# A change to a kernel

A Trainium2 kernel in Tile. Each change is traced through the code before it is run; then its result is given, and at the end why.

## The inputs

From the reference program:

~~~python
D_MODEL = 1024
BATCH = 1
SEQ = 1024
DEPTH = 2
HEAD_DIM = 64
A_HEADS = 4
A_WIDTH = A_HEADS * HEAD_DIM
DILATED_PATTERNS = ((128, 1), (512, 4), (2048, 16))
ALIBI_MAX_EXP = 8.0
B_HEADS = 6
B_Q_RANK = 256
B_KV_RANK = 128
B_NOPE = 64
B_ROPE = 32
B_V = 64
B_QK = B_NOPE + B_ROPE
B_WIDTH = B_HEADS * B_V
C_HEADS = 6
C_KV_HEADS = 2
C_WIDTH = C_HEADS * HEAD_DIM
C_KV_WIDTH = C_KV_HEADS * HEAD_DIM
MIX_WIDTH = A_WIDTH + B_WIDTH + C_WIDTH
GRID_W = 64
ROPE_THETA = 10000.0
Q_BLOCK = 128
NORM_EPS = 1e-6
MASK_VALUE = -1e30
IN_SPLITS = (A_WIDTH, A_WIDTH, A_WIDTH, A_WIDTH,
             B_Q_RANK, B_KV_RANK, B_ROPE, B_WIDTH,
             C_WIDTH, C_KV_WIDTH, C_KV_WIDTH, C_WIDTH)
IN_COLS = sum(IN_SPLITS)
kernel_name = 'hybrid_dilated_mla_axial_gqa_encoder'
_drawn_inputs = setup_inputs
def setup_inputs(seed: int = 0) -> dict:
    key = jax.random.key(seed)
    ks = jax.random.split(key, 16)
    def nrm(k, shape, scale):
        return jax.random.normal(k, shape, jnp.float32) * scale
    def gain(k, shape):
        return 1.0 + 0.02 * jax.random.normal(k, shape, jnp.float32)
    return {
        'x': jax.random.normal(ks[0], (BATCH, SEQ, D_MODEL), jnp.float32),
        'norm_g': gain(ks[1], (DEPTH, D_MODEL)),
        'w_in': nrm(ks[2], (DEPTH, D_MODEL, IN_COLS), D_MODEL ** -0.5),
        'a_q_norm_g': gain(ks[3], (DEPTH, HEAD_DIM)),
        'a_k_norm_g': gain(ks[4], (DEPTH, HEAD_DIM)),
        'b_q_lat_norm_g': gain(ks[5], (DEPTH, B_Q_RANK)),
        'b_kv_lat_norm_g': gain(ks[6], (DEPTH, B_KV_RANK)),
        'w_b_q_up': nrm(ks[7], (DEPTH, B_Q_RANK, B_HEADS * B_QK), B_Q_RANK ** -0.5),
        'w_b_kv_up': nrm(ks[8], (DEPTH, B_KV_RANK, B_HEADS * (B_NOPE + B_V)), B_KV_RANK ** -0.5),
        'b_q_norm_g': gain(ks[9], (DEPTH, B_QK)),
        'b_k_norm_g': gain(ks[10], (DEPTH, B_QK)),
        'c_q_norm_g': gain(ks[11], (DEPTH, HEAD_DIM)),
        'c_k_norm_g': gain(ks[12], (DEPTH, HEAD_DIM)),
        'w_out': nrm(ks[13], (DEPTH, MIX_WIDTH, D_MODEL), MIX_WIDTH ** -0.5),
    }
def setup_inputs(seed=0):
    import zlib
    import numpy as np
    out = dict(_drawn_inputs(seed))
    spreads = {}
    factors = {'norm_g': 8.0,
     'a_q_norm_g': 8.0,
     'a_k_norm_g': 8.0,
     'b_q_lat_norm_g': 8.0,
     'b_kv_lat_norm_g': 8.0,
     'b_q_norm_g': 8.0,
     'b_k_norm_g': 8.0,
     'c_q_norm_g': 8.0,
     'c_k_norm_g': 8.0}
    for name, (base, spread) in spreads.items():
        noise = np.random.default_rng([zlib.crc32(name.encode()), seed]).standard_normal(out[name].shape)
        drawn = base * np.exp(spread * noise) if base else spread * noise
        out[name] = jnp.asarray(drawn.astype(out[name].dtype))
    for name, factor in factors.items():
        out[name] = (out[name] * factor).astype(out[name].dtype)
    return out
~~~

## The kernel

This version passes the check below. Parts that the changes do not touch are left out, as marked.

~~~python
import math
from contextlib import ExitStack
import concourse.bass as bass
import concourse.tile as tile
from concourse import mybir
from concourse._compat import with_exitstack
F32 = mybir.dt.float32
F32R = mybir.dt.float32r
I32 = mybir.dt.int32
AF = mybir.ActivationFunctionType
ALU = mybir.AluOpType
AX = mybir.AxisListType
P = 128
SEQ = 1024
NCH = SEQ // P
DEPTH = 2
EPS = 1e-6
RSQRT_SEED = 0x5F3759DF
LAT = 416
BQK = 96
AH, BH, CH = 4, 6, 6
N_U = 30
@with_exitstack
def hybrid_encoder(
    ctx: ExitStack,
# ... lines 26 to 30 left out
):
    nc = tc.nc
    V, G, A, T = nc.vector, nc.gpsimd, nc.scalar, nc.tensor
    cp = ctx.enter_context(tc.tile_pool(name="consts", bufs=1))
    sp = ctx.enter_context(tc.tile_pool(name="work", bufs=1))
    pp = ctx.enter_context(tc.tile_pool(name="psum", bufs=2, space=bass.MemoryType.PSUM))
    dp = ctx.enter_context(tc.tile_pool(name="scratch", bufs=1, space=bass.MemoryType.DRAM))
    ctx.enter_context(tc.manual_schedule())
    uid = [0]
    def nm(s):
        uid[0] += 1
        return f"{s}_{uid[0]}"
    def U(dt=F32, shape=(P, SEQ)):
        return sp.tile(list(shape), dt, tag="U", name=nm("u"), bufs=N_U)
    def QB(dt=F32, shape=(P, 1152)):
        return sp.tile(list(shape), dt, tag="QB", name=nm("qb"), bufs=8)
    def H(dt=F32, shape=(P, 512)):
        return sp.tile(list(shape), dt, tag="H", name=nm("h"), bufs=4)
    def WR(dt=F32, shape=(P, 512)):
        return sp.tile(list(shape), dt, tag="Wr", name=nm("wr"), bufs=3)
    def WH(shape=(P, 512)):
        return sp.tile(list(shape), F32R, tag="Wh", name=nm("wh"), bufs=4)
    def WL(shape=(P, 512)):
        return sp.tile(list(shape), F32R, tag="Wl", name=nm("wl"), bufs=4)
    def SM(n, tag="sm", bufs=1, dt=F32):
        return sp.tile([P, n], dt, tag=tag, name=nm(tag), bufs=bufs)
    def PS():
        return pp.tile([P, 1024], F32, tag="S", name=nm("S"), bufs=2)
    def PT():
        return pp.tile([P, 512], F32, tag="T", name=nm("T"), bufs=4)
    def PA():
        return pp.tile([P, 512], F32, tag="T", name=nm("acc"), bufs=4)
    def f32(ap):
        return ap.bitcast(F32)
    ident = cp.tile([P, P], F32, name="ident")
    nc.sync.dma_start(ident, ident_in)
    ones = cp.tile([P, P], F32, name="ones")
    V.memset(ones, 1.0)
    cosc = cp.tile([P, NCH, 64], F32, name="cosc")
    sinc = cp.tile([P, NCH, 64], F32, name="sinc")
    cosb = cp.tile([P, NCH, 32], F32, name="cosb")
    sinb = cp.tile([P, NCH, 32], F32, name="sinb")
    def load_tables():
        nc.sync.dma_start(cosb, cosb_in)
        nc.sync.dma_start(sinb, sinb_in)
        nc.sync.dma_start(cosc, cosc_in)
        nc.sync.dma_start(sinc, sinc_in)
    def rsqrt(x, n, tag):
        y = SM(n, tag + "y", 2)
        a = SM(n, tag + "a", 1)
        yi, xi = y.bitcast(I32), x.bitcast(I32)
        V.tensor_scalar(yi, xi, 1, None, ALU.logical_shift_right)
        V.tensor_scalar(yi, yi, -1, RSQRT_SEED, ALU.mult, ALU.add)
        for _ in range(3):
            V.tensor_tensor(a, y, y, ALU.mult)
            V.scalar_tensor_tensor(a, a, -0.5, x, ALU.mult, ALU.mult)
            V.scalar_tensor_tensor(y, a, 1.5, y, ALU.add, ALU.mult)
        return y
    def head_factors(ss, reps, n, r, r2, tag):
        m = NCH * reps
        t = SM(m, tag + "t", 1)
        if r is None:
            V.tensor_scalar(t, ss, 1.0 / n, EPS, ALU.mult, ALU.add)
            return rsqrt(t, m, tag)
        tv = t.rearrange("p (c h) -> p c h", h=reps)
        V.tensor_tensor(tv, ss.rearrange("p (c h) -> p c h", h=reps),
                        r2.unsqueeze(2).to_broadcast([P, NCH, reps]), ALU.mult)
        V.tensor_scalar(t, t, 1.0 / n, EPS, ALU.mult, ALU.add)
        y = rsqrt(t, m, tag)
        yv = y.rearrange("p (c h) -> p c h", h=reps)
        V.tensor_tensor(yv, yv, r.unsqueeze(2).to_broadcast([P, NCH, reps]), ALU.mult)
        return y
    flip = [0]
    def split(raw, hi, lo, eng=None):
        A.activation(hi, raw, AF.Copy)
        if eng is None:
            flip[0] ^= 1
            eng = V if flip[0] else G
        eng.tensor_tensor(lo, raw, f32(hi), ALU.subtract)
    class Stream:
        def __init__(self):
            self.todo, self.ready = [], []
        def add(self, src, shape, wide=False):
            self.todo.append((src, shape, wide))
        def fetch(self, depth):
# ... lines 116 to 130 left out
        def hold(self):
            self.todo.append(None)
        def go_on(self):
            assert self.todo.pop(0) is None
        def next(self, depth=3):
            self.fetch(1)
            piece = self.ready.pop(0)
            self.fetch(depth)
            return piece
    ws = Stream()
    def x_prepare(k, x32, g_sb, xh, xl, ss):
        hi, lo = U(F32R), U(F32R)
        A.activation(hi, x32, AF.Copy, scale=g_sb[:, k:k + 1])
        V.scalar_tensor_tensor(lo, x32, g_sb[:, k:k + 1], f32(hi), ALU.mult, ALU.subtract)
        xh.append(hi)
        xl.append(lo)
        if k == 0:
            A.activation(ss, x32, AF.Square)
        else:
            sq = QB()[:, :SEQ]
            A.activation(sq, x32, AF.Square)
            G.tensor_tensor(ss, ss, sq, ALU.add)
    def banks8():
        t0, t1, a0, a1 = PT(), PT(), PA(), PA()
        s0, s1 = PS(), PS()
        return [t0, t1, a0, a1, s0[:, :512], s0[:, 512:], s1[:, :512], s1[:, 512:]]
    def project(n, xh, xl, before=None, depth=3):
        bk = banks8()
        for k in range(8):
            if before is not None:
                before(k)
            wh, wl = ws.next(depth)
            for c in range(NCH):
                o = bk[c][:, :n]
                s = slice(c * P, (c + 1) * P)
                T.matmul(o, xh[k][:, s], wh, start=(k == 0), stop=False)
                T.matmul(o, xl[k][:, s], wh, start=False, stop=False)
                T.matmul(o, xh[k][:, s], wl, start=False, stop=(k == 7))
        return bk
    x_scr = dp.tile([SEQ, SEQ], F32, name="x_scr")
    def load_gains(l):
        g = {}
        g["x"] = sp.tile([P, 8], F32, tag="gx", name=nm("gx"), bufs=2)
        nc.sync.dma_start(g["x"], norm_g[l])
        return g
    def load_gains2(l, g):
        g["lat"] = sp.tile([P, 3], F32, tag="glat", name=nm("glat"), bufs=1)
        nc.sync.dma_start(g["lat"], lat_g[l])
        ga = sp.tile([P, 2], F32, tag="ga", name=nm("ga"), bufs=1)
        for half in range(2):
            nc.sync.dma_start(ga[64 * half:64 * half + 64, :], a_g[l].rearrange("t d -> d t"))
        gaq = sp.tile([P, 1], F32, tag="gaq", name=nm("gaq"), bufs=1)
        V.tensor_scalar(gaq, ga[:, 0:1], 0.125, None, ALU.mult)
        g["aq"], g["ak"] = gaq, ga[:, 1:2]
        gb = sp.tile([P, 2], F32, tag="gb", name=nm("gb"), bufs=1)
        V.memset(gb, 1.0)
        nc.sync.dma_start(gb[0:64, :], b_g[l, :, 0:64].rearrange("t d -> d t"))
        gbq = sp.tile([P, 1], F32, tag="gbq", name=nm("gbq"), bufs=1)
        V.tensor_scalar(gbq, gb[:, 0:1], BQK ** -0.5, None, ALU.mult)
        g["bq"], g["bk"] = gbq, gb[:, 1:2]
        gpe = sp.tile([P, 2, 32], F32, tag="gpe", name=nm("gpe"), bufs=1)
# ... lines 192 to 195 left out
        gc = sp.tile([P, 8, 64], F32, tag="gc", name=nm("gc"), bufs=1)
        V.tensor_scalar(gc[:, 0:6, :], gc2[:, 0:1, :].to_broadcast([P, 6, 64]), 0.125, None, ALU.mult)
        V.tensor_copy(gc[:, 6:8, :], gc2[:, 1:2, :].to_broadcast([P, 2, 64]))
        g["c"] = gc
    state = {}
    stores = []
    def later(f):
        stores.append(f)
    def flush(keep=2):
        while len(stores) > keep:
            stores.pop(0)()
    def layer(l, xh, xl, ss, g, bg_x):
        qa = dp.tile([SEQ, 768], F32, name=nm("qa"))
        qc = dp.tile([SEQ, 640], F32, name=nm("qc"))
        va = dp.tile([SEQ, AH, P], F32, name=nm("va"))
        vc = dp.tile([SEQ, 2, P], F32, name=nm("vc"))
        vb = dp.tile([SEQ, BH, P], F32, name=nm("vb"))
        gates = dp.tile([8, P, SEQ], F32, name=nm("gates"))
        stats2 = dp.tile([AH, 2, SEQ], F32, name=nm("stats2"))
        scale2 = dp.tile([AH, SEQ], F32, name=nm("scale2"))
        bk = project(LAT, xh, xl, bg_x)
        rawl = []
        ssq = SM(NCH, "ssq")
        sskv = SM(NCH, "sskv")
        for c in range(NCH):
            if c % 2 == 0:
                rawl.append(U(F32, (P, 2, LAT)))
            A.activation(rawl[-1][:, c % 2, :], bk[c][:, :LAT], AF.Copy)
        if l == 0:
            load_tables()
        load_gains2(l, g)
        ps = PT()
        for c in range(NCH):
            T.matmul(ps[:, c:c + 1], ss[:, c * P:(c + 1) * P], ones[:, 0:1], start=True, stop=True)
# ... lines 230 to 245 left out
        kpe = sp.tile([P, NCH, 32], F32, tag="kpe", name=nm("kpe"), bufs=1)
# ... lines 247 to 260 left out
        def v_evac(c):
            vt = QB(F32R)[:, :768].rearrange("p (h e) -> p h e", e=P)
            src = bkv[c][:, :384].rearrange("p (h d) -> p h d", d=64)
            A.activation(vt[:, :, 0:64], src, AF.Copy, scale=r[:, c:c + 1])
            V.scalar_tensor_tensor(vt[:, :, 64:128], src, r[:, c:c + 1], f32(vt[:, :, 0:64]), ALU.mult, ALU.subtract)
            later(lambda: nc.sync.dma_start(va[c * P:(c + 1) * P], f32(vt[:, 0:4, :])))
            later(lambda: nc.sync.dma_start(vc[c * P:(c + 1) * P], f32(vt[:, 4:6, :])))
# ... lines 268 to 287 left out
        for half in range(2):
# ... lines 289 to 307 left out
        for c in range(NCH):
            s = slice(c * P, (c + 1) * P)
            pk, pv = PT(), PA()
            for o, w in ((pk[:, :384], slice(0, 384)), (pv[:, :384], slice(384, 768))):
                T.matmul(o, lat_h[2][:, s], kvh[:, w], start=True, stop=False)
                T.matmul(o, lat_l[2][:, s], kvh[:, w], start=False, stop=False)
                T.matmul(o, lat_h[2][:, s], kvl[:, w], start=False, stop=True)
            kv3 = kraw[c // 2][:, c % 2, :].rearrange("p (h d) -> p h d", d=BQK)
            A.activation(kv3[:, :, 0:64], pk[:, :384].rearrange("p (h d) -> p h d", d=64), AF.Copy)
            V.tensor_copy(kv3[:, :, 64:96], kpe[:, c:c + 1, :].to_broadcast([P, BH, 32]))
            pv3 = pv[:, :384].rearrange("p (h d) -> p h d", d=64)
            vt = U(F32R)[:, :768].rearrange("p (h e) -> p h e", e=P)
            A.activation(vt[:, :, 0:64], pv3, AF.Copy)
            V.tensor_tensor(vt[:, :, 64:128], pv3, f32(vt[:, :, 0:64]), ALU.subtract)
            later(lambda c=c, vt=vt: nc.sync.dma_start(vb[c * P:(c + 1) * P], f32(vt)))
        tasks = []
        credit = [0.0]
        def run(us):
            credit[0] += us
            while tasks and credit[0] >= tasks[0][0]:
                flush()
                cost, f = tasks.pop(0)
                credit[0] -= cost
                f()
        def task(cost, f):
            tasks.append((cost, f))
        ssb = SM(2 * NCH * BH, "ssb")
        ssb4 = ssb.rearrange("p (t c h) -> p t c h", t=2, h=BH)
        bf = {}
        def b_stat(t, c):
            raw = (qraw, kraw)[t][c // 2][:, c % 2, :]
            sq = U()[:, :576]
            A.activation(sq, raw, AF.Square)
            V.tensor_reduce(ssb4[:, t, c, :], sq.rearrange("p (h d) -> p h d", d=BQK), op=ALU.add, axis=AX.X)
        def b_factor():
            t = SM(2 * NCH * BH, "bt")
            V.tensor_scalar(t, ssb, 1.0 / BQK, EPS, ALU.mult, ALU.add)
            bf["f"] = rsqrt(t, 2 * NCH * BH, "fb").rearrange("p (t c h) -> p t c h", t=2, h=BH)
        def b_norm(t, j):
            raw = (qraw, kraw)[t][j]
            v = raw.rearrange("p c (h d) -> p (c h) d", d=BQK)
            f = bf["f"][:, t, 2 * j:2 * j + 2, :].rearrange("p c h -> p (c h)")
            (G if t else V).tensor_tensor(v, v, f.unsqueeze(2).to_broadcast([P, 2 * BH, BQK]), ALU.mult)
        def b_rope(t, j):
            raw = (qraw, kraw)[t][j]
# ... lines 353 to 367 left out
        for t in (0, 1):
            for c in range(NCH):
                task(0.8, lambda t=t, c=c: b_stat(t, c))
        task(2.7, b_factor)
        for t in (0, 1):
            for j in range(4):
                task(1.3, lambda t=t, j=j: b_norm(t, j))
        for t in (0, 1):
            for j in range(4):
                task(2.5, lambda t=t, j=j: b_rope(t, j))
        def evac_raw(bk):
            tiles = []
            for c in range(NCH):
                if c % 2 == 0:
                    tiles.append(U(F32, (P, 2, 512)))
                A.activation(tiles[-1][:, c % 2, :], bk[c], AF.Copy)
            return tiles
        def hd_stat(raw, dst, j):
            sq = U()
            A.activation(sq, raw[j].rearrange("p c n -> p (c n)"), AF.Square)
            V.tensor_reduce(dst[:, 16 * j:16 * j + 16], sq.rearrange("p (h d) -> p h d", d=64), op=ALU.add, axis=AX.X)
        craw = evac_raw(project(512, xh, xl, lambda k: run(3.0)))
        ssc = SM(64, "ssa")
        cf = {}
        def c_factor():
            cf["f"] = head_factors(ssc, 8, 64, r, r2, "fa")
        def c_norm(j):
            v = craw[j].rearrange("p c (h d) -> p (c h) d", d=64)
            V.tensor_tensor(v, v, cf["f"][:, 16 * j:16 * j + 16].unsqueeze(2).to_broadcast([P, 16, 64]), ALU.mult)
            G.tensor_tensor(craw[j], craw[j],
                            g["c"].rearrange("p h d -> p (h d)").unsqueeze(1).to_broadcast([P, 2, 512]), ALU.mult)
        def c_rope(j):
            t1, t2 = U(), U()
            v = craw[j].rearrange("p c (h d) -> p c h d", d=64)
            V.tensor_tensor(t1.rearrange("p (c h d) -> p c h d", c=2, d=64), v,
                            cosc[:, 2 * j:2 * j + 2, :].unsqueeze(2).to_broadcast([P, 2, 8, 64]), ALU.mult)
            for cc in range(2):
                src = craw[j][:, cc, :].rearrange("p (h b f i) -> p h b f i", b=2, f=2, i=16)
                dst = t2[:, 512 * cc:512 * cc + 512].rearrange("p (h b f i) -> p h b f i", b=2, f=2, i=16)
                sn = sinc[:, 2 * j + cc, :].rearrange("p (b f i) -> p b f i", f=2, i=16)
                for hf in range(2):
                    V.tensor_tensor(dst[:, :, :, hf, :], src[:, :, :, 1 - hf, :],
                                    sn[:, :, hf, :].unsqueeze(1).to_broadcast([P, 8, 2, 16]), ALU.mult)
            for cc in range(2):
                o = U()
                b = 512 * cc
                V.tensor_tensor(o[:, 0:384], t1[:, b:b + 384], t2[:, b:b + 384], ALU.add)
                dup = [q[:, b + 384:b + 512].rearrange("p (h d) -> p h d", d=64).unsqueeze(2).to_broadcast([P, 2, 2, 64])
                       for q in (t1, t2)]
                V.tensor_tensor(o[:, 384:640].rearrange("p (h t d) -> p h t d", t=2, d=64), dup[0], dup[1], ALU.add)
                c = 2 * j + cc
                later(lambda c=c, o=o: nc.sync.dma_start(qc[c * P:(c + 1) * P, :], o[:, :640]))
        for j in range(4):
            task(1.2, lambda j=j: hd_stat(craw, ssc, j))
        task(2.7, c_factor)
        for j in range(4):
            task(1.2, lambda j=j: c_norm(j))
            task(4.2, lambda j=j: c_rope(j))
        r_bc = U()
        ps = PS()
        for c in range(NCH):
            d = H()[:, :P]
            V.tensor_scalar(d, ident, r[:, c:c + 1], None, ALU.mult)
            T.matmul(ps[:, c * P:(c + 1) * P], ones, d, start=True, stop=True)
        A.activation(r_bc, ps, AF.Copy)
        def gate(m, hook=None):
            ps = [PT(), PT()]
            for k in range(8):
                if k % 4 == 0:
                    wh, wl = ws.next(3)
                w = slice((k % 4) * P, (k % 4) * P + P)
                for half in range(2):
                    s = slice(half * 512, half * 512 + 512)
                    T.matmul(ps[half], wh[:, w], xh[k][:, s], start=(k == 0), stop=False)
                    T.matmul(ps[half], wh[:, w], xl[k][:, s], start=False, stop=False)
                    T.matmul(ps[half], wl[:, w], xh[k][:, s], start=False, stop=(k == 7))
                run(0.8)
                if hook is not None:
                    hook(m, k)
            for half in range(2):
                s = slice(half * 512, half * 512 + 512)
                u = H()
                V.tensor_tensor(u, ps[half], r_bc[:, s], ALU.mult)
                A.activation(u, u, AF.Silu)
                later(lambda m=m, s=s, u=u: nc.sync.dma_start(gates[m, :, s], u))
        for m in range(4):
            gate(m)
        araw = evac_raw(project(512, xh, xl, lambda k: run(3.0)))
        ssa = SM(64, "ssa")
        af = {}
        def a_factor():
            af["f"] = head_factors(ssa, 8, 64, r, r2, "fa")
        def a_norm(c):
            o = U()
            src = araw[c // 2][:, c % 2, :].rearrange("p (h d) -> p h d", d=64)
            f = af["f"][:, 8 * c:8 * c + 8]
            V.tensor_tensor(o[:, 0:256].rearrange("p (h d) -> p h d", d=64), src[:, 0:4, :],
                            f[:, 0:4].unsqueeze(2).to_broadcast([P, 4, 64]), ALU.mult)
            V.tensor_tensor(o[:, 256:768].rearrange("p (h t d) -> p h t d", t=2, d=64),
                            src[:, 4:8, :].unsqueeze(2).to_broadcast([P, 4, 2, 64]),
                            f[:, 4:8].unsqueeze(2).unsqueeze(3).to_broadcast([P, 4, 2, 64]), ALU.mult)
            later(lambda c=c, o=o: nc.sync.dma_start(qa[c * P:(c + 1) * P, :], o[:, :768]))
        for j in range(4):
            task(1.2, lambda j=j: hd_stat(araw, ssa, j))
        task(2.7, a_factor)
        for c in range(NCH):
            task(1.0, lambda c=c: a_norm(c))
        yh, yl = [None] * 8, [None] * 8
        pairs = {}
        heads = [("b", h) for h in range(BH)] + [("c", h) for h in range(CH)]
        QT, KT, VT, TAB = {}, {}, {}, {}
        def b_prep(h, t, half):
            hd = ("b", h)
            if t == 0 and half == 0:
                QT[hd] = [U(F32R), U(F32R)]
            if t == 1 and half == 0:
                KT[hd] = [U(F32R), U(F32R)]
            hi, lo = (QT, KT)[t][hd]
            ps = PT()
            for i in range(4):
                c = 4 * half + i
                T.transpose(ps[0:BQK, i * P:(i + 1) * P],
                            (qraw, kraw)[t][c // 2][:, c % 2, h * BQK:(h + 1) * BQK], ident)
            s = slice(half * 512, half * 512 + 512)
            gg = g["bk" if t else "bq"][0:BQK]
            A.activation(hi[0:BQK, s], ps[0:BQK], AF.Copy, scale=gg)
            V.scalar_tensor_tensor(lo[0:BQK, s], ps[0:BQK], gg, f32(hi[0:BQK, s]), ALU.mult, ALU.subtract)
        def load_tok(src, col, half):
            t = WR(F32, (P, 4, P))
            nc.sync.dma_start(t, src[half * 512:(half + 1) * 512, col:col + P].rearrange("(c p) d -> p c d", p=P))
            return t
        def transpose4(tok):
            ps = PT()
            for i in range(4):
                T.transpose(ps[:, i * P:(i + 1) * P], tok[:, i, :], ident)
            return ps
        def scaled_split(hi, lo, ps, rows, gg):
            if gg is None:
                A.activation(hi, ps[rows], AF.Copy)
                V.tensor_tensor(lo, ps[rows], f32(hi), ALU.subtract)
            else:
                A.activation(hi, ps[rows], AF.Copy, scale=gg[rows])
                V.scalar_tensor_tensor(lo, ps[rows], gg[rows], f32(hi), ALU.mult, ALU.subtract)
        LO, HI = slice(0, 64), slice(64, 128)
        toks = {}
        def q_load(kind, src, pair, half):
            toks[kind, "q", pair, half] = load_tok(src, pair * P, half)
        def q_prep(kind, pair, half, gg):
            if half == 0:
                for i in range(2):
                    QT[kind, 2 * pair + i] = U(F32R)
            ps = transpose4(toks.pop((kind, "q", pair, half)))
            toks[kind, "qt", pair, half] = ps
            q_prep2(kind, pair, half, gg, 0)
        def q_prep2(kind, pair, half, gg, i):
            s = slice(half * 512, half * 512 + 512)
            q = QT[kind, 2 * pair + i]
            ps = toks[kind, "qt", pair, half]
            hi, lo = (HI, LO) if i else (LO, HI)
            scaled_split(q[hi, s], q[lo, s], ps, hi, gg)
        def k_load(kind, src, col, kv, half):
            toks[kind, "k", kv, half] = load_tok(src, col + kv * P, half)
        def k_prep(kind, kv, half, gg):
            if half == 0:
                KT[kind, kv] = [(QB(F32R)[:, :SEQ] if kind == "a" else U(F32R)) for _ in range(2)]
            ps = transpose4(toks.pop((kind, "k", kv, half)))
            s = slice(half * 512, half * 512 + 512)
            hi, lo = KT[kind, kv]
            scaled_split(hi[:, s], lo[:, s], ps, slice(0, P), gg)
        def v_load(src, hd):
            kind, h = hd
            t = (QB if kind == "c" else U)(F32R)[:, :SEQ].rearrange("p (c e) -> p c e", e=P)
            VT[hd] = t
            nc.sync.dma_start(f32(t), src[:, h, :].rearrange("(c p) e -> p c e", p=P))
        def v_block(hd, j):
            kind, h = hd
            return VT[hd if kind == "b" else ("c", h // 3)][:, j, :]
        Pt, Sx = {}, {}
        def qk(hd, c):
            kind, h = hd
            s = slice(c * P, (c + 1) * P)
            ps = PS()
            if kind == "b":
                (qh, ql), (kh, kl) = QT[hd], KT[hd]
                terms = [(qh[0:BQK], kh[0:BQK]), (ql[0:BQK], kh[0:BQK]), (qh[0:BQK], kl[0:BQK])]
            else:
                kh, kl = KT["c", h // 3]
                terms = [(QT[hd], kh), (QT[hd], kl)]
# ... lines 556 to 562 left out
        def soft(hd, c):
            ps, nmax = Sx.pop((hd, c))
            p = U()
            den = SM(1, "den", 6)
            A.activation(p, ps, AF.Exp, bias=nmax, accum_out=den)
            Pt[hd, c] = (p, den)
        def norm(hd, c):
            p, den = Pt[hd, c]
            rec = SM(1, "rec", 6)
            V.reciprocal(rec, den)
            G.tensor_scalar(p, p, rec, 1.0, ALU.mult, ALU.mult)
        accs, PTs = {}, {}
        def split_pt(ps):
            ph, pl = WH(), WL()
            A.activation(ph, ps, AF.Copy)
            V.tensor_tensor(pl, ps, f32(ph), ALU.subtract)
            return ph, pl
        def tv_t(hd, half, j):
            ps = PT()
            for i in range(4):
                T.transpose(ps[:, i * P:(i + 1) * P], Pt[hd, 4 * half + i][0][:, j * P:(j + 1) * P], ident)
            PTs[hd, half, j] = split_pt(ps)
            if j == 7:
                for i in range(4):
                    Pt.pop((hd, 4 * half + i))
        def tv_v(hd, half, j):
            if j == 0:
                accs[hd, half] = PA()
            acc = accs[hd, half]
            ph, pl = PTs.pop((hd, half, j))
            w = v_block(hd, j)
            T.matmul(acc, w, ph, start=(j == 0), stop=False)
            T.matmul(acc, w, pl, start=False, stop=(j == 7))
        def feat(hd):
            kind, h = hd
            n = h + {"a": 0, "b": AH, "c": AH + BH}[kind]
            return n // 2, n % 2
        def gate_load(fc):
            gt = U()
            nc.sync.dma_start(gt, gates[fc])
            pairs[fc] = [U(), gt]
        def fin_gate(fc, half):
            y, gt = pairs[fc]
            w = slice(half * 512, half * 512 + 512)
            G.tensor_tensor(y[:, w], y[:, w], gt[:, w], ALU.mult)
        def fin_split(fc, half):
            y, _ = pairs[fc]
            w = slice(half * 512, half * 512 + 512)
            if half == 0:
                yh[fc], yl[fc] = U(F32R), U(F32R)
            else:
                pairs.pop(fc)
            A.activation(yh[fc][:, w], y[:, w], AF.Copy)
            G.tensor_tensor(yl[fc][:, w], y[:, w], f32(yh[fc][:, w]), ALU.subtract)
        def tv_end(hd, half):
            acc = accs.pop((hd, half))
            fc, par = feat(hd)
            if fc not in pairs:
                gate_load(fc)
            rows = slice(64 * par, 64 * par + 64)
            y = pairs[fc][0]
            t0, t1 = H(), H()
            A.activation(t0[rows], acc[LO], AF.Copy)
            A.activation(t1[rows], acc[HI], AF.Copy)
            G.tensor_tensor(y[rows, half * 512:half * 512 + 512], t0[rows], t1[rows], ALU.add)
        Vs, Vcl, Sa, Pa, Xa, Xe = {}, {}, {}, {}, {}, {}
        def a_load_v(h):
            vs = QB(F32R)[:, :1152].rearrange("p (b e) -> p b e", e=P)
            nc.sync.dma_start(f32(vs[0:64, 0, :]), va[0:64, h, :])
            nc.sync.dma_start(f32(vs[:, 1:8, :]), va[64:960, h, :].rearrange("(b p) e -> p b e", p=P))
            nc.sync.dma_start(f32(vs[0:64, 8, :]), va[960:1024, h, :])
            vcl = QB(F32R)[:, :SEQ].rearrange("p (r s e) -> p r s e", r=4, s=2)
            for rr in range(4):
                nc.sync.dma_start(f32(vcl[:, rr]), va[:, h, :].rearrange("(s p r) e -> r p s e", p=P, r=4)[rr])
            Vs[h], Vcl[h] = vs, vcl.rearrange("p r s e -> p (r s) e")
        def a_load_tab(h):
            tab = sp.tile([P, 768], F32, tag="tab", name=nm("tab"), bufs=2)
            nc.sync.dma_start(tab, bias_in[h])
            TAB[h] = tab
        def a_win(n):
            k0 = 128 * n - 64
            return k0, (64 if n == 0 else 0), (192 if n == 7 else 256)
        def a_s(h, m):
            if m == 0:
                Xa[h] = sp.tile([P, 2, 24], F32, tag="st", name=nm("st"), bufs=3)
# ... lines 648 to 673 left out
        def a_exp(h, n):
            _, a, b = a_win(n)
            pt = Pa[h, n // 2][:, n % 2, :]
            nmx, den = Xa[h][:, 0], Xa[h][:, 1]
            A.activation(pt[:, a:b], pt[:, a:b], AF.Exp, bias=nmx[:, n:n + 1], scale=-1.0,
                         accum_out=den[:, n:n + 1])
            A.activation(pt[:, 256:512], pt[:, 256:512], AF.Exp, bias=nmx[:, 16 + n:17 + n], scale=-1.0,
                         accum_out=den[:, 16 + n:17 + n])
        def a_x1(h):
            st = Xa[h]
            dst = stats2[h].rearrange("t (s p r) -> p t r s", p=P, r=4)
            for i in range(2):
                nc.sync.dma_start(dst[:, i], st[:, i, 16:24].rearrange("p (r s) -> p r s", s=2))
            for i in range(2):
                nc.sync.dma_start(st[:, i, 8:16], stats2[h, i].rearrange("(c p) -> p c", p=P))
        def a_x2(h):
            st = Xa[h]
            mm, e = SM(8, "mm", 2), SM(16, "e", 2)
            ev = e.rearrange("p (w c) -> p w c", w=2)
            V.tensor_tensor(mm, st[:, 0, 0:8], st[:, 0, 8:16], ALU.min)
            V.tensor_tensor(ev, mm.unsqueeze(1).to_broadcast([P, 2, 8]),
                            st[:, 0, 0:16].rearrange("p (w c) -> p w c", w=2), ALU.subtract)
            Xe[h] = e
        def a_x3(h):
            A.activation(Xe[h], Xe[h], AF.Exp)
# ... lines 699 to 711 left out
        def a_norm_w(h, n):
            pt = Pa[h, n // 2][:, n % 2, :]
            a, b = (64 if n == 0 else 0), (192 if n == 7 else 256)
            G.tensor_scalar(pt[:, a:b], pt[:, a:b], Xa[h][0][:, n:n + 1], 1.0, ALU.mult, ALU.mult)
        def a_norm_c(h, n):
            pt = Pa[h, n // 2][:, n % 2, :]
            G.tensor_scalar(pt[:, 256:512], pt[:, 256:512], Xa[h][1][:, n:n + 1], 1.0, ALU.mult, ALU.mult)
        def a_t(h, i):
            ps = PT()
            def pw(n):
                return Pa[h, n // 2][:, n % 2, :]
# ... lines 723 to 743 left out
        def a_v(h, i):
# ... lines 745 to 760 left out
            if i == 5:
                accs["a", h, 1] = PA()
            def mm(half, q0, w, rows, cols, start=False, stop=False):
                o = accs["a", h, half][LO, q0 * P:q0 * P + (cols.stop - cols.start)]
                T.matmul(o, w[rows, LO], ph[rows, cols], start=start, stop=False, skip_group_check=True)
                T.matmul(o, w[rows, LO], pl[rows, cols], start=False, stop=False, skip_group_check=True)
                T.matmul(o, w[rows, HI], ph[rows, cols], start=False, stop=stop, skip_group_check=True)
# ... lines 768 to 801 left out
        LAG_D = 12
# ... lines 803 to 805 left out
        def put(s, f, pri=5):
            at_slot.setdefault(s, []).append((pri, len(at_slot.get(s, [])), f))
        for i, hd in enumerate(heads):
# ... lines 809 to 814 left out
        def a_slot(k):
            return base_a + AS0 + 2 * k
# ... lines 817 to 833 left out
        for i, hd in enumerate(heads):
# ... lines 835 to 845 left out
        for h in range(AH):
# ... lines 847 to 850 left out
            if h % 2:
                for half in range(2):
                    put(base_a + AT0 + 8 * h + 10 + half, lambda h=h, half=half: fin_gate(h // 2, half), 6)
                    put(base_a + AT0 + 8 * h + 12 + half, lambda h=h, half=half: fin_split(h // 2, half), 6)
        turns = (-21, -19, -17, -13)
        for i, hd in enumerate(heads):
            kind, h = hd
            s = start[hd]
            if kind == "b":
                put(s - 18 if h else s - 6, lambda hd=hd: v_load(vb, hd), 8)
                for t in (0, 1):
                    for half in range(2):
                        put(s + turns[2 * t + half], lambda h=h, t=t, half=half: b_prep(h, t, half), 7)
                continue
            if h % 2 == 0:
                for half in range(2):
                    at = s + turns[half]
                    put(at - 8, lambda h=h, half=half: q_load("c", qc, h // 2, half), 8)
                    put(at, lambda h=h, half=half: q_prep("c", h // 2, half, None), 7)
                    put(at + 1, lambda h=h, half=half: q_prep2("c", h // 2, half, None, 1), 7)
            if h % 3 == 0:
                for half in range(2):
                    at = s + turns[2 + half]
                    put(at - 8, lambda h=h, half=half: k_load("c", qc, 384, h // 3, half), 8)
                    put(at, lambda h=h, half=half: k_prep("c", h // 3, half, None), 7)
                put(s - 18, lambda h=h: v_load(vc, ("c", h // 3)), 8)
        for h in range(AH):
            s = a_slot(4 * h)
            if h % 2 == 0:
                for half in range(2):
                    at = s - 9 + 2 * half
                    put(at - 6, lambda h=h, half=half: q_load("a", qa, h // 2, half), 8)
                    put(at, lambda h=h, half=half: q_prep("a", h // 2, half, g["aq"]), 7)
                    put(at + 1, lambda h=h, half=half: q_prep2("a", h // 2, half, g["aq"], 1), 7)
            for half in range(2):
                at = s - 4 + 2 * half
                put(at - 6, lambda h=h, half=half: k_load("a", qa, 256, h, half), 8)
                put(at, lambda h=h, half=half: k_prep("a", h, half, g["ak"]), 7)
            put(s - 8, lambda h=h: a_load_tab(h), 8)
            put(base_a + AT0 + 8 * h - 8, lambda h=h: a_load_v(h), 8)
        def slot(s):
            for _, _, f in sorted(at_slot.pop(s, []), key=lambda e: e[:2]):
                f()
        def slots(upto):
            while state["slot"] < upto:
                slot(state["slot"])
                state["slot"] += 1
        state["slot"] = min(at_slot)
        def hook(m, k):
            slots(8 * (m - 7) + k - 9 + state["lead"])
        state["lead"] = 0
        for m in range(4, 8):
            gate(m, hook)
        run(1e9)
        flush(0)
        end = max(at_slot)
# ... lines 907 to 913 left out
        def out_part(ps, w2, ks):
            for k in ks:
                wh, wl = w2[k // 4]
                w = slice((k % 4) * P, (k % 4) * P + P)
                for half in range(2):
                    s = slice(half * 512, half * 512 + 512)
                    T.matmul(ps[:, s], wh[:, w], yh[k][:, s], start=(k == 0), stop=False)
                    T.matmul(ps[:, s], wh[:, w], yl[k][:, s], start=False, stop=False)
                    T.matmul(ps[:, s], wl[:, w], yh[k][:, s], start=False, stop=(k == 7))
        def out_end(m, ps):
            xr = QB()[:, :SEQ]
            nc.sync.dma_start(xr, x_t[m * P:(m + 1) * P, :] if l == 0 else x_scr[m * P:(m + 1) * P, :])
            V.tensor_tensor(xr, ps, xr, ALU.add)
            if l + 1 < DEPTH:
                nc.sync.dma_start(x_scr[m * P:(m + 1) * P, :], xr)
                x_prepare(m, xr, ng["x"], nxh, nxl, nss)
            else:
                nc.sync.dma_start(out_t[m * P:(m + 1) * P, :], xr)
# ... lines 932 to 965 left out
    xh, xl = [], []
    ss = QB()[:, :SEQ]
    loaded = []
    def x_load(k):
        while len(loaded) < min(k + 3, 8):
            i = len(loaded)
            t = QB()[:, :SEQ]
            nc.sync.dma_start(t, x_t[i * P:(i + 1) * P, :])
            loaded.append(t)
    def bring(k):
        x_load(k)
        while len(xh) < min(k + 2, 8):
            i = len(xh)
            x_prepare(i, loaded[i], g["x"], xh, xl, ss)
    for l in range(DEPTH):
        xh, xl, ss, g = layer(l, xh, xl, ss, g, bring if l == 0 else None)
_INS = ["x_t", "norm_g", "w_lat", "w_v", "w_a", "w_c", "w_g", "w_q_up", "w_kv_up", "w_out",
# ... lines 983 to 987 left out
    def rot(pos):
        ang = pos[:, None] * freqs[None, :]
        c, s = np.cos(ang), np.sin(ang)
        return np.concatenate([c, c], 1), np.concatenate([-s, s], 1)
    def lay(a):
        return np.ascontiguousarray(a.reshape(NCH, P, -1).transpose(1, 0, 2).astype(np.float32))
    cb, sb = rot(t)
    cr, sr = rot(np.floor(t / 64).astype(np.float32))
    cc, sc = rot(np.mod(t, 64).astype(np.float32))
# ... lines 997 to 1010 left out
    return dict(ident=np.eye(P, dtype=np.float32), cosc=lay(cosc), sinc=lay(sinc),
                cosb=lay(cb), sinb=lay(sb), bias=bias)
def _layout(x, norm_g, w_in, a_q_norm_g, a_k_norm_g, b_q_lat_norm_g, b_kv_lat_norm_g,
            w_b_q_up, w_b_kv_up, b_q_norm_g, b_k_norm_g, c_q_norm_g, c_k_norm_g, w_out):
    import numpy as np
    L = DEPTH
    w_in = np.asarray(w_in)
    w_out = np.asarray(w_out)
    kv = np.asarray(w_b_kv_up).reshape(L, P, BH, 2, 64).transpose(0, 1, 3, 2, 4).reshape(L, P, 768)
    gcols = np.concatenate([w_in[:, :, 768:1024], w_in[:, :, 1440:1824], w_in[:, :, 2464:2848]], 2)
    def blocks(w):
        return w.reshape(L, 8, P, 8, P).transpose(0, 3, 2, 1, 4)
# ... lines 1023 to 1041 left out
def kernel(**inputs):
# ... lines 1043 to 1047 left out
    for name, a in _layout(**inputs).items():
        arrays[f"in_{name}_dram"] = a
        args.append(nc.dram_tensor(f"in_{name}_dram", a.shape, mybir.dt.from_np(a.dtype), kind="ExternalInput").ap())
    args.append(nc.dram_tensor("out_0_dram", (SEQ, SEQ), F32, kind="ExternalOutput").ap())
# ... lines 1052 to 1056 left out
~~~

## The check

Each version is built for the chip and then run in the instruction-level simulator with its race detector on. The run must end, and the outputs must be finite and agree with the reference within bounds. A version can fail by a data race, a semaphore race, a deadlock, NaN or inf, wrong values, a read of memory that it has not written, or a refusal by the build. The simulator fills memory that was never written with NaN and refuses most reads of bytes that still belong to an earlier tile. Tile gives a tile its slot at its first write; tiles of one tag take their slots in the order in which the code first writes them, while other ready work may be reordered; a deadlock over slots is found when the kernel is built.

## Change 1, to the kernel above

~~~diff
--- before.py
+++ after.py
@@ -19,7 +19,7 @@
 LAT = 416
 BQK = 96
 AH, BH, CH = 4, 6, 6
-N_U = 30
+N_U = 29
 @with_exitstack
 def hybrid_encoder(
     ctx: ExitStack,
@@ -45,7 +45,7 @@
     def QB(dt=F32, shape=(P, 1152)):
         return sp.tile(list(shape), dt, tag="QB", name=nm("qb"), bufs=8)
     def H(dt=F32, shape=(P, 512)):
-        return sp.tile(list(shape), dt, tag="H", name=nm("h"), bufs=4)
+        return sp.tile(list(shape), dt, tag="H", name=nm("h"), bufs=6)
     def WR(dt=F32, shape=(P, 512)):
         return sp.tile(list(shape), dt, tag="Wr", name=nm("wr"), bufs=3)
     def WH(shape=(P, 512)):
@@ -205,8 +205,8 @@
         while len(stores) > keep:
             stores.pop(0)()
     def layer(l, xh, xl, ss, g, bg_x):
-        qa = dp.tile([SEQ, 768], F32, name=nm("qa"))
-        qc = dp.tile([SEQ, 640], F32, name=nm("qc"))
+        qk_a = dp.tile([2, 4, P, SEQ], F32, name=nm("qk_a"))
+        qk_c = dp.tile([2, 4, P, SEQ], F32, name=nm("qk_c"))
         va = dp.tile([SEQ, AH, P], F32, name=nm("va"))
         vc = dp.tile([SEQ, 2, P], F32, name=nm("vc"))
         vb = dp.tile([SEQ, BH, P], F32, name=nm("vb"))
@@ -382,6 +382,21 @@
                     tiles.append(U(F32, (P, 2, 512)))
                 A.activation(tiles[-1][:, c % 2, :], bk[c], AF.Copy)
             return tiles
+        def turn(raw, dst, pair, half, gg):
+            ps = PT()
+            for i in range(4):
+                c = 4 * half + i
+                T.transpose(ps[:, i * P:(i + 1) * P], raw[c // 2][:, c % 2, pair * P:(pair + 1) * P], ident)
+            hi, lo = H(F32R), H(F32R)
+            if gg is None:
+                A.activation(hi, ps, AF.Copy)
+                V.tensor_tensor(lo, ps, f32(hi), ALU.subtract)
+            else:
+                A.activation(hi, ps, AF.Copy, scale=gg)
+                V.scalar_tensor_tensor(lo, ps, gg, f32(hi), ALU.mult, ALU.subtract)
+            s = slice(half * 512, half * 512 + 512)
+            later(lambda: nc.sync.dma_start(dst[0, pair, :, s], f32(hi)))
+            later(lambda: nc.sync.dma_start(dst[1, pair, :, s], f32(lo)))
         def hd_stat(raw, dst, j):
             sq = U()
             A.activation(sq, raw[j].rearrange("p c n -> p (c n)"), AF.Square)
@@ -408,21 +423,16 @@
                 for hf in range(2):
                     V.tensor_tensor(dst[:, :, :, hf, :], src[:, :, :, 1 - hf, :],
                                     sn[:, :, hf, :].unsqueeze(1).to_broadcast([P, 8, 2, 16]), ALU.mult)
-            for cc in range(2):
-                o = U()
-                b = 512 * cc
-                V.tensor_tensor(o[:, 0:384], t1[:, b:b + 384], t2[:, b:b + 384], ALU.add)
-                dup = [q[:, b + 384:b + 512].rearrange("p (h d) -> p h d", d=64).unsqueeze(2).to_broadcast([P, 2, 2, 64])
-                       for q in (t1, t2)]
-                V.tensor_tensor(o[:, 384:640].rearrange("p (h t d) -> p h t d", t=2, d=64), dup[0], dup[1], ALU.add)
-                c = 2 * j + cc
-                later(lambda c=c, o=o: nc.sync.dma_start(qc[c * P:(c + 1) * P, :], o[:, :640]))
+            V.tensor_tensor(craw[j].rearrange("p c n -> p (c n)"), t1, t2, ALU.add)
         for j in range(4):
             task(1.2, lambda j=j: hd_stat(craw, ssc, j))
         task(2.7, c_factor)
         for j in range(4):
             task(1.2, lambda j=j: c_norm(j))
-            task(4.2, lambda j=j: c_rope(j))
+            task(4.4, lambda j=j: c_rope(j))
+            if j % 2:
+                for pair in range(4):
+                    task(0.7, lambda j=j, pair=pair: turn(craw, qk_c, pair, j // 2, None))
         r_bc = U()
         ps = PS()
         for c in range(NCH):
@@ -457,21 +467,17 @@
         af = {}
         def a_factor():
             af["f"] = head_factors(ssa, 8, 64, r, r2, "fa")
-        def a_norm(c):
-            o = U()
-            src = araw[c // 2][:, c % 2, :].rearrange("p (h d) -> p h d", d=64)
-            f = af["f"][:, 8 * c:8 * c + 8]
-            V.tensor_tensor(o[:, 0:256].rearrange("p (h d) -> p h d", d=64), src[:, 0:4, :],
-                            f[:, 0:4].unsqueeze(2).to_broadcast([P, 4, 64]), ALU.mult)
-            V.tensor_tensor(o[:, 256:768].rearrange("p (h t d) -> p h t d", t=2, d=64),
-                            src[:, 4:8, :].unsqueeze(2).to_broadcast([P, 4, 2, 64]),
-                            f[:, 4:8].unsqueeze(2).unsqueeze(3).to_broadcast([P, 4, 2, 64]), ALU.mult)
-            later(lambda c=c, o=o: nc.sync.dma_start(qa[c * P:(c + 1) * P, :], o[:, :768]))
+        def a_norm(j):
+            v = araw[j].rearrange("p c (h d) -> p (c h) d", d=64)
+            V.tensor_tensor(v, v, af["f"][:, 16 * j:16 * j + 16].unsqueeze(2).to_broadcast([P, 16, 64]), ALU.mult)
         for j in range(4):
             task(1.2, lambda j=j: hd_stat(araw, ssa, j))
         task(2.7, a_factor)
-        for c in range(NCH):
-            task(1.0, lambda c=c: a_norm(c))
+        for j in range(4):
+            task(1.2, lambda j=j: a_norm(j))
+            if j % 2:
+                for pair in range(4):
+                    task(0.7, lambda j=j, pair=pair: turn(araw, qk_a, pair, j // 2, g["aq"] if pair < 2 else g["ak"]))
         yh, yl = [None] * 8, [None] * 8
         pairs = {}
         heads = [("b", h) for h in range(BH)] + [("c", h) for h in range(CH)]
@@ -492,48 +498,20 @@
             gg = g["bk" if t else "bq"][0:BQK]
             A.activation(hi[0:BQK, s], ps[0:BQK], AF.Copy, scale=gg)
             V.scalar_tensor_tensor(lo[0:BQK, s], ps[0:BQK], gg, f32(hi[0:BQK, s]), ALU.mult, ALU.subtract)
-        def load_tok(src, col, half):
-            t = WR(F32, (P, 4, P))
-            nc.sync.dma_start(t, src[half * 512:(half + 1) * 512, col:col + P].rearrange("(c p) d -> p c d", p=P))
-            return t
-        def transpose4(tok):
-            ps = PT()
-            for i in range(4):
-                T.transpose(ps[:, i * P:(i + 1) * P], tok[:, i, :], ident)
-            return ps
-        def scaled_split(hi, lo, ps, rows, gg):
-            if gg is None:
-                A.activation(hi, ps[rows], AF.Copy)
-                V.tensor_tensor(lo, ps[rows], f32(hi), ALU.subtract)
-            else:
-                A.activation(hi, ps[rows], AF.Copy, scale=gg[rows])
-                V.scalar_tensor_tensor(lo, ps[rows], gg[rows], f32(hi), ALU.mult, ALU.subtract)
         LO, HI = slice(0, 64), slice(64, 128)
-        toks = {}
-        def q_load(kind, src, pair, half):
-            toks[kind, "q", pair, half] = load_tok(src, pair * P, half)
-        def q_prep(kind, pair, half, gg):
-            if half == 0:
-                for i in range(2):
-                    QT[kind, 2 * pair + i] = U(F32R)
-            ps = transpose4(toks.pop((kind, "q", pair, half)))
-            toks[kind, "qt", pair, half] = ps
-            q_prep2(kind, pair, half, gg, 0)
-        def q_prep2(kind, pair, half, gg, i):
-            s = slice(half * 512, half * 512 + 512)
-            q = QT[kind, 2 * pair + i]
-            ps = toks[kind, "qt", pair, half]
-            hi, lo = (HI, LO) if i else (LO, HI)
-            scaled_split(q[hi, s], q[lo, s], ps, hi, gg)
-        def k_load(kind, src, col, kv, half):
-            toks[kind, "k", kv, half] = load_tok(src, col + kv * P, half)
-        def k_prep(kind, kv, half, gg):
-            if half == 0:
-                KT[kind, kv] = [(QB(F32R)[:, :SEQ] if kind == "a" else U(F32R)) for _ in range(2)]
-            ps = transpose4(toks.pop((kind, "k", kv, half)))
-            s = slice(half * 512, half * 512 + 512)
-            hi, lo = KT[kind, kv]
-            scaled_split(hi[:, s], lo[:, s], ps, slice(0, P), gg)
+        def q_load(src, hd, first):
+            n = hd[1]
+            t = QT[hd] = U(F32R)
+            rows = slice(64 * (n % 2), 64 * (n % 2) + 64)
+            for i, half in enumerate((LO, HI)):
+                nc.sync.dma_start(f32(t[half, :]), src[i, first + n // 2, rows, :])
+        def k_load(src, hd, first):
+            n = hd[1]
+            rows = slice(64 * (n % 2), 64 * (n % 2) + 64)
+            KT[hd] = [(QB(F32R)[:, :SEQ] if hd[0] == "a" else U(F32R)) for _ in range(2)]
+            for i in range(2):
+                for half in (LO, HI):
+                    nc.sync.dma_start(f32(KT[hd][i][half, :]), src[i, first + n // 2, rows, :])
         def v_load(src, hd):
             kind, h = hd
             t = (QB if kind == "c" else U)(F32R)[:, :SEQ].rearrange("p (c e) -> p c e", e=P)
@@ -862,31 +840,15 @@
                     for half in range(2):
                         put(s + turns[2 * t + half], lambda h=h, t=t, half=half: b_prep(h, t, half), 7)
                 continue
-            if h % 2 == 0:
-                for half in range(2):
-                    at = s + turns[half]
-                    put(at - 8, lambda h=h, half=half: q_load("c", qc, h // 2, half), 8)
-                    put(at, lambda h=h, half=half: q_prep("c", h // 2, half, None), 7)
-                    put(at + 1, lambda h=h, half=half: q_prep2("c", h // 2, half, None, 1), 7)
+            put(s - 22, lambda hd=hd: q_load(qk_c, hd, 0), 8)
             if h % 3 == 0:
-                for half in range(2):
-                    at = s + turns[2 + half]
-                    put(at - 8, lambda h=h, half=half: k_load("c", qc, 384, h // 3, half), 8)
-                    put(at, lambda h=h, half=half: k_prep("c", h // 3, half, None), 7)
+                put(s - 20, lambda h=h: k_load(qk_c, ("c", h // 3), 3), 8)
                 put(s - 18, lambda h=h: v_load(vc, ("c", h // 3)), 8)
         for h in range(AH):
             s = a_slot(4 * h)
-            if h % 2 == 0:
-                for half in range(2):
-                    at = s - 9 + 2 * half
-                    put(at - 6, lambda h=h, half=half: q_load("a", qa, h // 2, half), 8)
-                    put(at, lambda h=h, half=half: q_prep("a", h // 2, half, g["aq"]), 7)
-                    put(at + 1, lambda h=h, half=half: q_prep2("a", h // 2, half, g["aq"], 1), 7)
-            for half in range(2):
-                at = s - 4 + 2 * half
-                put(at - 6, lambda h=h, half=half: k_load("a", qa, 256, h, half), 8)
-                put(at, lambda h=h, half=half: k_prep("a", h, half, g["ak"]), 7)
-            put(s - 8, lambda h=h: a_load_tab(h), 8)
+            put(s - 8, lambda h=h: q_load(qk_a, ("a", h), 0), 8)
+            put(s - 7, lambda h=h: k_load(qk_a, ("a", h), 2), 8)
+            put(s - 6, lambda h=h: a_load_tab(h), 8)
             put(base_a + AT0 + 8 * h - 8, lambda h=h: a_load_v(h), 8)
         def slot(s):
             for _, _, f in sorted(at_slot.pop(s, []), key=lambda e: e[:2]):
~~~

### Trace

1. The hunks, in order.
 - `N_U` goes from 30 to 29, and `H` bufs from 4 to 6.
 - DRAM `qa`, `qc` become `qk_a`, `qk_c`, each `[2, 4, P, SEQ]`.
 - New `turn` uses one `PT()` (PSUM tag "T", 4 bufs), four transposes, two `H(F32R)` tiles and two deferred stores.
 - `c_rope` writes its sum back into `craw[j]`. Its task cost is 4.4, and four `turn` tasks follow each odd `j`.
 - `a_norm` works in place on `araw[j]`, also with `turn` tasks.
 - `q_load`, `k_load` become plain DMAs into `QT`, `KT`. `load_tok`, `transpose4`, `scaled_split` and the prep functions go.
 - The slot table is re-timed to match.

2. Space. A U slot is 1024 × 4 = 4096 bytes per partition and an H slot 512 × 4 = 2048. One U less and two H more is −4096 + 4096 = 0. Tag "Wr" keeps its size. SBUF is unchanged.

3. Layout of the turned data. For C, `craw` has 512 columns: pairs 0 to 2 are the six query heads, and pair 3 is the two key heads. `q_load(qk_c, hd, 0)` with n = 5 reads pair 2, rows 64 to 127; `k_load(..., 3)` with n = 1 reads pair 3, rows 64 to 127. For A, pairs 0 and 1 are queries and 2 and 3 keys, and `first` is 0 and 2. Each index meets its columns.

4. Do the two halves still pair correctly in `qk`? The terms are `(QT[hd], kh), (QT[hd], kl)`. The new Q tile holds hi in rows 0–63 and lo in 64–127; `KT` holds the same 64 key rows in both halves. The sum is (q_hi + q_lo)·k_hi plus the same with k_lo. The removed code put hi in the upper half for odd heads, but K was duplicated, so the order of halves does not matter. Keys `("c", h // 3)` and `("a", h)` match the lookup printed for C. The use of A's tiles is in `a_s`, which is left out.

5. `turn` captures. `hi`, `lo`, `s`, `pair`, `dst` are locals of one call, so the undefaulted lambdas see their own values. For j = 1, half = 0 it reads `craw[0]` and `craw[1]`, both already rotated. For j = 3, half = 1 it reads `craw[2]`, `craw[3]`. `c_rope` reads `craw[j]` into `t1`, `t2` before overwriting it. The gains `g["aq"]`, `g["ak"]` are `[P, 1]` and duplicated over both halves. Values are sound.

6. H slots. `run` calls `flush()` before each task, leaving at most 2 pending stores. A `turn` adds 2, making 4. A gate's end adds two `u` tiles, making 6, which is exactly the count. Do they pile up further? Each gate gives 8 × 0.8 = 6.4 of credit and the dearest task costs 4.4, so while tasks remain some task, and so a flush, comes in each gate. H closes for those gates.

7. PSUM tag "T". Who holds its four banks when a `turn` runs? In `gate`, two `PT()` are held, so a third is free. In `project`, however, `banks8` takes `PT(), PT(), PA(), PA()`, all four slots of "T", plus both of "S". These accumulate from k = 0 to `stop=(k == 7)`, and in the 512-column projections only `evac_raw`, after `project` returns, reads them. `project(512, xh, xl, lambda k: run(3.0))` runs tasks at the head of each k. Does any `turn` fall due there?

8. Credits by hand. B tasks: 16 × 0.8 = 12.8, +2.7 = 15.5, +8 × 1.3 = 25.9, +8 × 2.5 = 45.9. The C projection grants 8 × 3.0 = 24.0, so only B tasks run there. C tasks are then appended: four `hd_stat` to 50.7, `c_factor` to 53.4, norm 0 to 54.6, rope 0 to 59.0, norm 1 to 60.2, rope 1 to 64.6, then four `turn` at 65.3, 66.0, 66.7, 67.4. Gates 0 to 3 grant 4 × 6.4 = 25.6, making 49.6: no `turn` yet.

9. The A projection. Its grants reach 52.6 (k=0), 55.6, 58.6, 61.6, 64.6 (k=4), 67.6 (k=5), 70.6, 73.6 (k=7). Before the matmuls of k = 5, credit 67.6 covers 67.4, so all four C turns of half 0 are issued inside the A projection. Rounding at 64.6 moves only rope 1 between k = 4 and k = 5. The visible `run` calls are all of them that follow the definition, apart from omitted lines whose functions do not lead here.

10. What does that first `turn` need? `ps = PT()` is first written by `T.transpose(ps[:, ...], ...)`, which needs a "T" slot. The slots are held by `bk[0]` to `bk[3]` of the A projection, first written at k = 0. They are freed only after the copies `A.activation(tiles[-1][:, c % 2, :], bk[c], AF.Copy)`. Those copies need the matmuls of k = 5, 6 and 7, which the code issues on TensorE after the transposes.

11. Could anything break the cycle? The kernel enters `tc.manual_schedule()`, so the code's order is the intended TensorE order. The Trainium skill states that matmuls start and complete in program order on TensorE, with only weight loads pulled ahead, so a waiting transpose would hold the later matmuls. Only a builder that moved the k = 5 to 7 matmuls ahead of the blocked transposes would escape. The data of those matmuls is independent of the turn, but such a move is not shown. In the code before the change, the printed tasks (`b_stat`, `b_factor`, `b_norm`, `hd_stat`, `c_factor`, `c_norm`, `c_rope`, `a_factor`, `a_norm`) use no PSUM tile; `b_rope` is partly left out. So the cycle is new with `turn`.

12. Remaining places. The A turns now end at 81.4 + 17.9 = 99.3, against 73.6 + 25.6 = 99.2 granted by the end of gate 7, so the last waits for `run(1e9)`. Whether a load of `qk_a` could precede its store depends on `base_a`, which is left out. A U total cannot be formed either. F32R destinations written through `f32(...)` DMAs follow the form of `v_load`.

13. Weighing. Layout, gains, captures, SBUF and H close. The failing place is the "T" slot: the first C `turn`, inside the A projection at k = 5, asks for a fifth tile while four accumulators cannot be drained until later TensorE work. It is met at build time on any schedule that keeps the code's TensorE order. The forecast is a deadlock over PSUM slots. The remaining doubt is reordering by the builder.

Verdict before the run: it deadlocks (chance of passing: 14 in 100).

### Result

The version deadlocked.

~~~text
DeadlockException: Deadlock detected!
Tile T_370_2069 (needed by I-2070, InstMatmult from kernel.py::389) is waiting for a slot of tag 'T' of pool 'psum' (bufs=4); all of that tag's slots are held by T_341_1871, T_342_1872, acc_343_1873, acc_344_1874.
If the tiles on a line above must be live at the same time, raise bufs= for their tag or give some of them another tag.
  line 1014, in kernel: with tile.TileContext(nc) as tc:
~~~

## Trying a fix

Steps 7 to 10 found it: `T_370` is the fifth tile of tag 'T', wanted by the transpose I-2070 of `turn`; `T_341`, `T_342`, `acc_343`, `acc_344` are the A projection's undrained banks. The repair tried here keeps every `turn` outside `project`, without dropping its credit.

~~~diff
--- before.py
+++ after.py
@@ -323,13 +323,13 @@
         tasks = []
         credit = [0.0]
-        def run(us):
+        def run(us, banks=True):
             credit[0] += us
-            while tasks and credit[0] >= tasks[0][0]:
+            while tasks and credit[0] >= tasks[0][0] and (banks or not tasks[0][2]):
                 flush()
-                cost, f = tasks.pop(0)
+                cost, f, _ = tasks.pop(0)
                 credit[0] -= cost
                 f()
-        def task(cost, f):
-            tasks.append((cost, f))
+        def task(cost, f, psum=False):
+            tasks.append((cost, f, psum))
         ssb = SM(2 * NCH * BH, "ssb")
         ssb4 = ssb.rearrange("p (t c h) -> p t c h", t=2, h=BH)
@@ -402,5 +402,5 @@
             A.activation(sq, raw[j].rearrange("p c n -> p (c n)"), AF.Square)
             V.tensor_reduce(dst[:, 16 * j:16 * j + 16], sq.rearrange("p (h d) -> p h d", d=64), op=ALU.add, axis=AX.X)
-        craw = evac_raw(project(512, xh, xl, lambda k: run(3.0)))
+        craw = evac_raw(project(512, xh, xl, lambda k: run(3.0, False)))
         ssc = SM(64, "ssa")
         cf = {}
@@ -433,5 +433,5 @@
             if j % 2:
                 for pair in range(4):
-                    task(0.7, lambda j=j, pair=pair: turn(craw, qk_c, pair, j // 2, None))
+                    task(0.7, lambda j=j, pair=pair: turn(craw, qk_c, pair, j // 2, None), True)
         r_bc = U()
         ps = PS()
@@ -463,5 +463,5 @@
         for m in range(4):
             gate(m)
-        araw = evac_raw(project(512, xh, xl, lambda k: run(3.0)))
+        araw = evac_raw(project(512, xh, xl, lambda k: run(3.0, False)))
         ssa = SM(64, "ssa")
         af = {}
@@ -478,5 +478,5 @@
             if j % 2:
                 for pair in range(4):
-                    task(0.7, lambda j=j, pair=pair: turn(araw, qk_a, pair, j // 2, g["aq"] if pair < 2 else g["ak"]))
+                    task(0.7, lambda j=j, pair=pair: turn(araw, qk_a, pair, j // 2, g["aq"] if pair < 2 else g["ak"]), True)
         yh, yl = [None] * 8, [None] * 8
         pairs = {}
~~~

Both projections now stop at a `turn` and keep the credit, so the first run in gate 4 catches up at 74.4; there `gate` holds two of the four banks. Each task is still preceded by a flush, so six H tiles suffice. C turns still end at 81.4, in gate 5. The new burst, and the hidden U total of 29 and slot timing of `qk_a` loads, are the remaining risks. Chance of passing: 77 in 100.

The patched version passed the check.

The run confirms that the patch cures the fault; the patched version was not run on a chip. The catch-up in gate 4, H, U and the `qk_a` loads passed together. It also holds back other tasks: `c_norm(2)` and `c_rope(2)`, queued behind the turns and free of PSUM, also wait for gate 4, which is more order than needed. The flag on the C projection holds back nothing, as only B tasks are queued there.

## Why change 1 failed

The deciding rule is the slot rule shown in the message, together with the code's order: a tile waits for a slot until a holder is released, and under `manual_schedule()` a transpose waiting on TensorE keeps the matmuls behind it waiting. Before the change the printed tasks took no PSUM tile, so the credits could place them anywhere in a projection. `b_rope` is partly left out, but that version passed.

On a chip. The build stops while the instructions are being ordered, so no program exists and nothing reaches a chip.

The trace in hindsight. The forecast was right. Steps 7 to 10 decided it, and the recount agrees with them. The result settles step 11's doubt: the builder did not move the k = 5 to 7 matmuls ahead of the waiting transposes.

Step 12's doubts, whether a load of `qk_a` could precede its store and whether the U tiles suffice, rested on left-out lines. The failing run did not reach them; the patched version, with the same loads, stores and `N_U`, passed. Step 4 left A's use of its tiles to the left-out `a_s`, and that too passed.

To carry over. When a change gives a background task a tile of a shared tag, in PSUM or in SBUF, sum the task credits to find where the task is issued. Check that the code running there does not already hold every slot of that tag until work that must itself come after the task's waiting instruction, as later work on the same engine does under `manual_schedule()`.
